# A change to a kernel

A Trainium2 kernel in Tile for eight cores. Each change is traced through the code before it is run; then its result is given, and at the end why.

## The inputs

From the reference program:

~~~python
D_MODEL = 1024
BATCH = 1
SEQ = 1024
DEPTH = 2
N_A = max(1, DEPTH // 2)
N_B = DEPTH - N_A
D_CONV = D_MODEL
CONV_K = 3
N_HEADS = 16
HEAD_DIM = D_MODEL // N_HEADS
D_ATTN = N_HEADS * HEAD_DIM
Q_BLOCK = 128
EPS = 1e-6
DEPTH_2 = 1
HEAD_DIM_2 = 64
SWA_HEADS = 8
SWA_KV_HEADS = 2
SWA_GROUP = SWA_HEADS // SWA_KV_HEADS
WINDOW = 128
DIFF_HEADS = 4
DIFF_VDIM = 2 * HEAD_DIM_2
BLOCK = 128
D_FF = 2816
CONV_WIDTH = 3
RMS_EPS = 1e-6
NEG_INF = -1e30
SWA_Q = SWA_HEADS * HEAD_DIM_2
SWA_KV = SWA_KV_HEADS * HEAD_DIM_2
DIFF_QK = DIFF_HEADS * 2 * HEAD_DIM_2
DIFF_V = DIFF_HEADS * DIFF_VDIM
IN_COLS = SWA_Q + 2 * SWA_KV + 2 * DIFF_QK + DIFF_V + 2 * D_MODEL
_drawn_inputs = setup_float32
def setup_float32(seed=0):
    out = dict(first_inputs(seed))
    for name, value in second_inputs(seed + 1).items():
        if name != "x":
            out[name + "_2"] = value
    return out
def setup_float32(seed=0):
    import zlib
    import numpy as np
    out = dict(_drawn_inputs(seed))
    spreads = {}
    factors = {'a_mod_b': 3.803,
     'a_norm_g': 3.612,
     'kv_mod_b': 8.0,
     'kv_norm_g': 8.0,
     'b_mod_b': 8.0,
     'b_norm_g': 8.0,
     'final_norm_g': 2.803,
     'norm1_g_2': 8.0,
     'swa_sinks_2': 200.0,
     'diff_subln_g_2': 45.981,
     'norm2_g_2': 8.0,
     'conv_b_2': 25.121,
     'final_g_2': 22.742}
    for name, (base, spread) in spreads.items():
        noise = np.random.default_rng([zlib.crc32(name.encode()), seed]).standard_normal(out[name].shape)
        drawn = base * np.exp(spread * noise) if base else spread * noise
        out[name] = __import__('jax').numpy.asarray(drawn.astype(out[name].dtype))
    for name, factor in factors.items():
        out[name] = (out[name] * factor).astype(out[name].dtype)
    return out
def setup_inputs():
    return {k: jnp.asarray(v).astype(jnp.bfloat16) for k, v in setup_float32(0).items()}
~~~

## The kernel

This version passes the check below. Parts that the changes do not touch are left out, as marked.

~~~python
import math
import numpy as np
import ml_dtypes
from concourse import mybir
import concourse.bass as bass
from concourse.libnrt import PhysicalAddress, logical_to_physical_core_id
from concourse.kernels.custom_comms.operand import DstId, get_peer_info, remote_transfer
from concourse.kernels.custom_comms.mesh import tile_mesh_allgather_device, tile_mesh_alltoall_device
G = [list(range(8))]
BF, F16, F32, F32R = mybir.dt.bfloat16, mybir.dt.float16, mybir.dt.float32, mybir.dt.float32r
AF = mybir.ActivationFunctionType
ALU = mybir.AluOpType
AX = mybir.AxisListType
EPS = 1e-6
# ... lines 15 to 25 left out
def _tables():
    bias = np.zeros((8, 128, 2, 256), np.float32)
# ... lines 28 to 48 left out
def kernel(tc, ins, outs):
    nc = tc.nc
    out = outs[0]
    V, S, T, P, Y = nc.vector, nc.scalar, nc.tensor, nc.gpsimd, nc.sync
# ... lines 53 to 61 left out
    with contextlib.ExitStack() as es:
        cp = es.enter_context(tc.sbuf_pool(name="const", bufs=1))
# ... lines 64 to 72 left out
        def sm():
            return ps.tile([128, 512], F32, name="psmall")
# ... lines 75 to 80 left out
        def wbig():
            return wb.tile([128, 8, 1024], BF, name="wbig")
        CH = [(0, 128), (128, 128), (256, 96)]
        rows = {}
        class Rows:
# ... lines 86 to 91 left out
            def ld(self, key, ap_, n, w=128, eng=None):
                rows[key] = (self.pp, self.used)
# ... lines 94 to 96 left out
            def spread(self):
                pv = sm()
                T.matmul(pv[:, 0:self.n], self.t[0:self.n, :], IDB[0:self.n, 0:self.n], start=True, stop=True)
                V.tensor_copy(self.pp[:], pv[:, 0:self.n])
        def col(key, n):
            t, o = rows[key]
            return t[:, o:o + n]
        def kp(t):
            return t.rearrange("(k p) -> k p", p=128)
        def kpn(t):
            return t.rearrange("(k p) n -> p k n", p=128)
# ... lines 108 to 110 left out
        def ydma(**kw):
            i = Y.dma_start(**kw)
            if gate_ins[0] is not None:
                tc.add_manual_dep(i.ins, gate_ins[0].ins.name,
                                  mybir.DependencyInfo(mybir.DependencyClass.Sync, mybir.DependencyReason.DATA),
                                  reason="prefetch window")
                gate_ins[0] = None
            return i
# ... lines 119 to 121 left out
        vac.ld("c", kp(ins["c"][0]), 8, eng=Y)
        S.dma_start(out=idb[:], in_=cst_d[:, 0, :])
        wm1 = wbig()
        Y.dma_start(out=wm1[:, :, 0:384], in_=kpn(ins["a_mod_w"][0]))
        va1.ld("ab", kp(ins["a_mod_b"][0]), 3)
        va1.ld("ag", kp(ins["a_norm_g"][0]), 8)
# ... lines 128 to 133 stand in the diff
        S.activation(tick[:], ones32[:, 0:1], AF.Silu)
        xall = hp.tile([128, 8, 1024], BF, name="hts")
        xsrc = ins["x"][0]
        def ld_x(a, b):
            ydma(out=xall[:, a:b, :], in_=xsrc[a * 128:b * 128, :].rearrange("(r p) n -> p r n", p=128))
# ... lines 139 to 141 left out
        def ld_wA(g):
            ydma(out=wA[:, :, g, :], in_=kpn(ins["a_w_in"][0][:, bass.ds(pid128 + g * 1024, 128)]))
        ld_wA(1)
        ld_wA(2)
        order = tc.manual_schedule(engines={mybir.EngineType.PE, mybir.EngineType.Activation, mybir.EngineType.DVE, mybir.EngineType.SP})
        order.__enter__()
# ... lines 148 to 150 left out
        def silu_c(j, key):
            S.activation(csl[:, j, :], col(key, 8), AF.Silu)
# ... lines 153 to 156 left out
        def modmm(dst, w, coff, n, which, bkey):
            p_ = sm()
# ... lines 159 to 163 left out
            V.tensor_tensor(dst, pr[:, :, 0], col(bkey, n), op=ALU.add)
            return V.tensor_tensor(dst, dst, pr[:, :, 1], op=ALU.add)
        def scale_of(dst, mod, gkey):
            return V.scalar_tensor_tensor(dst, mod, 1.0, col(gkey, 8), op0=ALU.add, op1=ALU.mult)
# ... lines 168 to 170 left out
        tile_mesh_allgather_device(tc, mA[:], modA[:], "R p f -> S p R f", replica_groups=G)
        mAf = mA[:].rearrange("p a b -> p (a b)")
        sA = cp.tile([128, 8], F32, name="sA")
        def ldw(src):
            t = wbig()
            for h in range(4):
                ydma(out=t[:, 2 * h:2 * h + 2, :], in_=kpn(src)[:, 2 * h:2 * h + 2, :])
# ... lines 178 to 186 stand in the diff
        def residual(px, g, xin, xout, key):
            ss = cp.tile([128, 3], F32, name="ss_" + key)
            for i, (p_, c0, c1) in enumerate(px):
                V.tensor_tensor(xout[:, c0:c1], p_, g[:, c0:c1], op=ALU.mult)
                V.tensor_tensor(xout[:, c0:c1], xout[:, c0:c1], xin[:, c0:c1], op=ALU.add)
                junk = sc.tile([128, 1024], BF, name="pt", bufs=2)
                S.activation(junk[:, c0:c1], xout[:, c0:c1], AF.Square, accum_out=ss[:, i:i + 1])
# ... lines 194 to 211 stand in the diff
            return p_
        def tables(fn, src=None):
            src_ = ones32[:, 0:1] if src is None else src
            S.activation(tick[0:src_.shape[0], :], src_, fn, scale=1.0 if src is None else 0.0)
        def modulate(dst, p_, s_, sh, k0=0, k1=8):
            for k in range(k0, k1):
                src = p_[k // 2][:, (k % 2) * 128:(k % 2) * 128 + 128]
                if (k // 2) % 2:
                    S.activation(dst[:, k, :], src, AF.Identity, bias=sh[:, k:k + 1], scale=s_[:, k:k + 1])
                else:
                    V.tensor_scalar(dst[:, k, :], src, s_[:, k:k + 1], sh[:, k:k + 1], op0=ALU.mult, op1=ALU.add)
        def hts():
            return hp.tile([128, 8, 8, 128], F16, name="hts")
        def gather(p_, specs):
# ... lines 226 to 228 left out
            with tc.collective(replica_groups=G, shared_outs=[t[:] for t in ts], sems=len(ts) * len(pcs)) as cc:
                w = []
                for (s_, sh), m_, t in zip(specs, mine, ts):
                    for (a, b) in pcs:
                        modulate(m_, p_, s_, sh, a, b)
                        sem = cc.sems[len(w)]
                        inc = cc.remote_dma_broadcast_einops(t[:, a:b], m_[:, a:b], remote_sem=sem, repeat="R p k f -> S p k R f")
                        w.append((sem, inc, t[:, a:b]))
                for sem, inc, d in w:
                    cc.wait_inc(sem, inc, acquire=[d])
            return mine, ts
        def own16():
            return sc.tile([128, 8, 128], F16, name="own16", bufs=3)
        def alltoall(pairs):
            with tc.collective(replica_groups=G, shared_outs=[d for d, _ in pairs], sems=len(pairs)) as cc:
                w = []
                for sem, (d, m_) in zip(cc.sems, pairs):
                    w.append((sem, cc.remote_dma_broadcast_einops(d, m_, remote_sem=sem, rearrange="R p S f -> S p R f"), d))
                for sem, inc, d in w:
                    cc.wait_inc(sem, inc, acquire=[d])
        def gate_rows(gcols, n, key, mul=1.0):
            p_ = sm()
            T.matmul(p_[0:n, 0:128], gcols, id32[:], start=True, stop=True)
            rws = cp.tile([n, 128], F32, name="grow_" + key)
            V.tensor_scalar(rws[:], p_[0:n, 0:128], mul, None, op0=ALU.mult)
            d = nc.dram_tensor("gdram_" + key, (n, 128), F32)
            Y.dma_start(out=d[:, :], in_=rws[:])
            return d
        def gate_load(d, i, **kw):
            t = ap.tile([128, 1024], F32, name="gbc", **(kw or dict(tag="qq", bufs=2)))
            ydma(out=t[:], in_=d[8 * i:8 * i + 8, :].rearrange("a b -> (a b)").unsqueeze(0).to_broadcast([128, 1024]))
            return t
        id16 = cp.tile([128, 128], F16, name="id16")
        V.tensor_copy(id16[:], id32[:])
# ... lines 263 to 265 left out
        def x_turn(a, b):
            for R in range(a, b):
# ... lines 268 to 271 left out
                if R % 2:
                    S.copy(xT[R // 4][:, :, R % 4, :], src)
                else:
                    V.tensor_copy(xT[R // 4][:, :, R % 4, :], src)
        def x_sq(R):
            junk = sc.tile([128, 1024], BF, name="pt", bufs=2)
            S.activation(junk[:], xall[:, R, :], AF.Square, accum_out=ssA[:, R:R + 1])
# ... lines 279 to 285 stand in the diff
            p_ = big()
            T.matmul(p_[:, 0:512], ones32[:], dg[:].rearrange("p a b -> p (a b)"), start=True, stop=True)
            S.copy(rbc[:, half * 512:half * 512 + 512], p_[:, 0:512])
        x_sq(0)
# ... lines 290 to 303 left out
        ydma(out=cst[:], in_=cst_d[:, 1:6, :])
        TRI, ONES, MSTICK, MKQ, MQK = [cst[:, i, :] for i in range(5)]
        wR = [ap.tile([128, 8, 2, 128], F32R, name="wR%d" % j, tag=t) for j, t in enumerate(("spt", "St"))]
        def w_scale(g, cuts, eng):
            for ks in cuts:
                n = ks.stop - ks.start
                eng.tensor_tensor(wR[g // 2][:, ks, g % 2, :], wA[:, ks, g, :], sA[:, ks].unsqueeze(2).to_broadcast([128, n, 128]), op=ALU.mult)
        one = (slice(0, 8),)
        w_scale(1, (slice(0, 4), slice(4, 8)), V)
        x_sq(3)
        w_scale(2, one, V)
        dg = x_rstd(0)
        bcol = cp.tile([128, 4], F32, name="bcol")
        ydma(out=wm1[:, :, 384:640], in_=kpn(ins["kv_mod_w"][:, :]))
        va2.ld("c2", kp(ins["c_2"][0]), 8, eng=Y)
        va2.ld("kvb", kp(ins["kv_mod_b"][:]), 2, eng=Y)
        ydma(out=wm1[:, :, 640:1024], in_=kpn(ins["b_mod_w"][0]))
# ... lines 321 to 387 left out
        ydma(out=xb[:], in_=xsrc[bass.ds(pid128, 128), :])
# ... lines 389 to 400 left out
        w_scale(0, one, P)
# ... lines 402 to 411 left out
        tz = rscale(pz, 0)
        tb = rscale(pb0, 0)
        dg = x_rstd(1)
        zgate(tz, cv)
        finish_y(tb, cv, 0)
        pc = in_mm(1, 1)
        x_rbc(1, dg)
# ... lines 419 to 425 left out
        tz = rscale(pz, 1)
        tb = rscale(pb1, 1)
        modB = cp.tile([128, 11], F32, name="modB")
        modmm(modB[:, 0:2], wm1, 384, 2, 0, "kvb")
# ... lines 430 to 436 stand in the diff
        with tc.collective(replica_groups=G, shared_outs=[mB[:], yr[:]], sems=2) as cc:
            n0 = cc.remote_dma_broadcast_einops(mB[:], modB[:], remote_sem=cc.sems[0], repeat="R p f -> S p R f")
            n1 = cc.remote_dma_broadcast_einops(yr[:], y16[:], remote_sem=cc.sems[1], rearrange="R p S f -> S p R f")
            cc.wait_inc(cc.sems[1], n1, acquire=[yr[:]])
            cc.wait_inc(cc.sems[0], n0, acquire=[mB[:]])
# ... lines 442 to 447 left out
        scale_of(s2[:], mADf[:, 32:40], "n2")
# ... lines 449 to 452 left out
        order.__exit__(None, None, None)
        order = tc.manual_schedule(engines={mybir.EngineType.PE, mybir.EngineType.SP})
        order.__enter__()
        warm(10)
        px = rp_tiles()
        for p_, c0, c1 in px:
            for k in range(8):
                i = T.matmul(p_, yr[:, k, :], w_aout[:, k, c0:c1], start=k == 0, stop=k == 7)
                if c0 + k == 0:
                    after(i)
                    w_z = ldw(qzw[:, 1024:2048])
        x1 = ap.tile([128, 1024], F32, name="x1")
        ss = residual(px, gA, xb, x1, "b")
        warm(8)
        p_ = norm_T(x1, root(ss, "b"))
        (hb, hk), (HB, HK) = gather(p_, [(sB, mBBf[:, 0:8]), (sKV, mKVf[:, 0:8])])
        order.__exit__(None, None, None)
        order = tc.manual_schedule(engines={mybir.EngineType.PE, mybir.EngineType.Activation, mybir.EngineType.SP})
        order.__enter__()
        qst_t = ap.tile([128, 2, 1024], F16, name="qst_t", tag="qq", bufs=2)
        kst_t = ap.tile([128, 2, 1024], F16, name="kst_t", tag="qq", bufs=2)
        qst = [qst_t[:, h, :] for h in range(2)]
# ... lines 475 to 482 left out
        def up_halves(w, H):
            p_ = [sm(), sm()]
# ... lines 485 to 489 left out
        zraw = f4k()
        gall = gate_rows(gcol[:], 24, "m")
        def z_half(half):
            p_ = sm()
# ... lines 494 to 496 left out
            V.tensor_scalar(zraw[:, half * 512:half * 512 + 512], p_[:], 0.5, None, op0=ALU.mult)
        z_half(0)
        pq = up_halves(wB[:, :, 0, :], HB)
        for h in range(2):
            a = slice(64 * h, 64 * h + 64)
            for b in range(2):
                S.activation(qst[h][64 * b:64 * b + 64, 0:512], pq[0][a, :], AF.Copy, scale=0.125)
# ... lines 504 to 509 stand in the diff
            for n in range(2):
                o = slice(n * 512, n * 512 + 512)
                S.copy(kst[h][a, o], pk[n][a, :])
                got_k = V.tensor_tensor(kst[h][b, o], pk[n][a, :], kst[h][a, o], op=ALU.subtract)
        after(got_k)
        gB = gate_load(gall, 0, tag="t4b")
        fng = ap.tile([128, 1024], BF, name="fng", tag="fng")
# ... lines 517 to 527 stand in the diff
        spt = [ap.tile([128, OFF[8]], BF, name="spt", tag="spt"), hp.tile([128, OFF[8]], BF, name="hts")]
        St = [ap.tile([128, OFF[8]], BF, name="St", tag="St"), hp.tile([128, OFF[8]], BF, name="hts")]
        vst = [ap.tile([128, 8, 128], F16, name="vst%d" % h, tag="t2%s" % "ab"[h]) for h in range(2)]
        def pieces(c0):
# ... lines 532 to 537 left out
        def strip(c0):
            return (big(), 0) if c0 < 512 else (sm(), 512)
        def qk(h, kb):
# ... lines 541 to 547 left out
            S.activation(spt[h][:, OFF[kb]:OFF[kb + 1]], pzt[:, c0 - z0:1024 - z0], AF.Softplus)
        def sums(h):
            s_, t_ = spt[h], St[h]
            for kb in range(6, -1, -1):
                if kb == 6:
                    V.tensor_copy(t_[:, OFF[6] + 128:OFF[7]], s_[:, OFF[7]:OFF[8]])
                else:
                    V.tensor_copy(t_[:, OFF[kb] + 128:OFF[kb] + 256], s_[:, OFF[kb + 1]:OFF[kb + 1] + 128])
                    V.tensor_tensor(t_[:, OFF[kb] + 256:OFF[kb + 1]], s_[:, OFF[kb + 1] + 128:OFF[kb + 2]],
                                    t_[:, OFF[kb + 1] + 128:OFF[kb + 2]], op=ALU.add)
        def v_fill():
            for half in range(2):
                p_ = sm()
                for k in range(8):
                    T.matmul(p_[:], wB[:, k, 2, :], HK[:, k, 4 * half:4 * half + 4, :].rearrange("p a b -> p (a b)"), start=k == 0, stop=k == 7)
                    if k % 2:
                        yield
                V.tensor_copy(vT[:, 1 + half * 512:513 + half * 512], p_[:])
            for half in range(2):
# ... lines 567 to 569 left out
                p_ = sm()
                for k in range(4):
                    T.matmul(p_[:, k * 128:(k + 1) * 128], vd[:, k * 128:(k + 1) * 128], id32[:], start=True, stop=True)
                    if k % 2:
                        yield
                p4 = p_[:].rearrange("p (k f) -> p k f", k=4)
                ks = slice(4 * half, 4 * half + 4)
                for h in range(2):
# ... lines 578 to 594 stand in the diff
        for h in range(2):
            for kb in range(8):
                qk(h, kb)
                next(fill, None)
# ... lines 599 to 603 left out
        tables(AF.Exp)
        wi = ins["w_in_2"][0]
# ... lines 606 to 617 left out
        Y.dma_start(out=wV[:, :, 128:192], in_=dsl(kvh + 640, 64))
        sink = cp.tile([128, 1], BF, name="sink")
        Y.dma_start(out=sink[:], in_=ins["swa_sinks_2"][:, :].to_broadcast([128, 1]))
        lpt = cp.tile([128, 4, 64], BF, name="lpt")
# ... lines 622 to 627 stand in the diff
        def suffix(h, kb):
            c0 = 128 * kb
            pf, z0 = strip(c0)
            for (s_, e_) in pieces(c0):
                t_ = max(s_, c0 + 128)
                T.matmul(pf[:, s_ - z0:e_ - z0], TRI, spt[h][:, OFF[kb] + s_ - c0:OFF[kb] + e_ - c0], start=True, stop=t_ >= e_)
                if t_ < e_:
                    T.matmul(pf[:, t_ - z0:e_ - z0], ONES, St[h][:, OFF[kb] + t_ - c0:OFF[kb] + e_ - c0], start=False, stop=True)
            pt = sc.tile([128, 1024], F16, name="pP", tag="f2k", bufs=3)
            S.activation(pt[:, c0:1024], pf[:, c0 - z0:1024 - z0], AF.Exp, scale=-1.0)
            return pt
        def weigh(h, kb, pt):
            c0 = 128 * kb
            if kb == 0:
                pos[h] = [sm(), sm()]
            for (s_, e_) in pieces(c0):
                hf = s_ // 512
                T.matmul(pos[h][hf][:, s_ - 512 * hf:e_ - 512 * hf], vst[h][:, kb, :], pt[:, s_:e_], start=kb == 0, stop=kb == 3 + 4 * hf)
                if kb == 3 + 4 * hf:
                    a, b = slice(64 * h, 64 * h + 64), slice(64 - 64 * h, 128 - 64 * h)
                    p_ = pos[h][hf]
                    V.tensor_copy(lo[a, hf * 512:hf * 512 + 512], p_[b, :])
                    for qb in range(4 * hf, 4 * hf + 4):
                        o = (qb % 4) * 128
                        og_i[0] = V.scalar_tensor_tensor(og[a, qb, :], p_[a, o:o + 128], vT[a, 128 * qb + 128:128 * qb + 129],
                                               lo[a, qb * 128:qb * 128 + 128], op0=ALU.add, op1=ALU.add)
# ... lines 654 to 659 left out
        for t in todo:
            weigh(*t)
        szT = ap.tile([128, 8, 128], F16, name="szT", tag="t2c")
        zth = f4k()
# ... lines 664 to 676 stand in the diff
        for p_, c0, c1 in px:
            for k in range(8):
                T.matmul(p_, oz[:, k, :], w_bout[:, k, c0:c1], start=k == 0, stop=k == 7)
        x2p, xw = f4k(), f4k()
        ss = cp.tile([128, 2, 3], F32, name="ss_c")
# ... lines 682 to 703 stand in the diff
        sgt = ap.tile([128, 2, 1024], F16, name="sgt", tag="t4b")
        sg = [sgt[:, j, :] for j in range(2)]
        def gate_mm(w):
            pgs = []
            for half in range(2):
                pg = sm()
# ... lines 710 to 715 left out
        def gate_act(j, pgs):
            for half in range(2):
                S.activation(sg[j][:, half * 512:half * 512 + 512], pgs[half][:], AF.Tanh, scale=0.5)
        gate_act(0, gate_mm(w_ga))
        qkd = ap.tile([128, 2, 1024], F16, name="qkd", tag="qq", bufs=2)
        qks = ap.tile([128, 2, 1024], F16, name="qks", tag="qq", bufs=2)
        qd, kd = qkd[0:67, 0, :], qkd[0:67, 1, :]
        qs, ks = qks[0:65, 0, :], qks[0:65, 1, :]
        va = ap.tile([128, 8, 129], F16, name="va", tag="t2c")
        vs = ap.tile([128, 8, 65], F16, name="vs")
        P.memset(qd[64:67, :], 1.0)
        P.memset(qd[64:65, :], 0.0)
        P.memset(ks[64:65, :], 1.0)
        P.memset(qs[64:65, :], 0.0)
        P.memset(va[:, :, 128:129], 1.0)
        P.memset(vs[:, :, 64:65], 1.0)
        Y.dma_start(out=kd[64:67, :], in_=aug_d[bass.ds(pid, 1), :, :].rearrange("a t f -> (a t) f"))
        pk = up_halves(wK, H2)
        after(S.copy(kd[0:64, 0:512], pk[0][0:64, :]))
        w_o2 = ldw(ins["w_out_2"][0])
        wU = wp.tile([128, 8, 704], BF, name="wU", tag="wA")
        wu = ins["w_up_2"][0]
# ... lines 738 to 743 stand in the diff
        pq = up_halves(wQ, H2)
        S.activation(qd[0:64, 0:512], pq[0][0:64, :], AF.Copy, scale=0.125)
        V.tensor_scalar(qd[0:64, 512:1024], pq[1][0:64, :], 0.125, None, op0=ALU.mult)
        S.activation(qs[0:64, 0:512], pq[0][64:128, :], AF.Copy, scale=0.125)
        V.tensor_scalar(qs[0:64, 512:1024], pq[1][64:128, :], 0.125, None, op0=ALU.mult)
        sinkf = cp.tile([128, 1], F32, name="sinkf")
        V.tensor_copy(sinkf[:], sink[:])
# ... lines 751 to 754 left out
        V.reduce_sum(lps[:], lpr[:], axis=AX.X)
        S.activation(lps[:], lps[:], AF.Exp)
        lam_init = 0.8 - 0.6 * math.exp(0.0)
        nlam = cp.tile([128, 1], F32, name="nlam")
# ... lines 759 to 765 stand in the diff
        def v_block(R):
            pvv = sm()
            for k in range(8):
                T.matmul(pvv[:, 0:192], H2[:, k, R, :], wV[:, k, :], start=k == 0, stop=k == 7)
            if R < 5:
                S.copy(va[:, R, 0:128], pvv[:, 0:128])
                S.copy(vs[:, R, 0:64], pvv[:, 128:192])
# ... lines 773 to 775 left out
        def max_diff(n):
            c1 = 128 * (n + 1)
            pt_ = big() if c1 > 512 else sm()
            for s_ in range(0, c1, 512):
                e_ = min(c1, s_ + 512)
                d = e_ == c1
                T.matmul(pt_[:, s_:e_], qd[:, n * 128:c1], kd[:, s_:e_], start=True, stop=not d)
                if d:
                    T.matmul(pt_[:, c1 - 128:c1], IDB, MQK, start=False, stop=True)
            V.reduce_max(mxd[:, n:n + 1], pt_[:, 0:c1], axis=AX.X)
        def max_swa(n2):
            pt_ = sm()
            for j in range(2):
                n = 2 * n2 + j
                o = j * 256
                if n == 0:
                    T.matmul(pt_[:, o + 128:o + 256], qs[0:64, 0:128], ks[0:64, 0:128], start=True, stop=False)
                    T.matmul(pt_[:, o + 128:o + 256], IDB, bt[:, 0, 128:256], start=False, stop=True)
                else:
                    T.matmul(pt_[:, o:o + 256], qs[0:64, n * 128:n * 128 + 128], ks[0:64, n * 128 - 128:n * 128 + 128], start=True, stop=False)
                    T.matmul(pt_[:, o:o + 256], IDB, bt[:, 0, :], start=False, stop=True)
            if n2 == 0:
                V.reduce_max(mxs[:, 0:1], pt_[:, 128:256], axis=AX.X)
                V.reduce_max(mxs[:, 1:2], pt_[:, 256:512], axis=AX.X)
            else:
                V.reduce_max(mxs[:, 2 * n2:2 * n2 + 2], pt_[:].rearrange("p (a b) -> p a b", b=256), axis=AX.X)
        def put_max(j, dst):
            pm = [sm(), sm()]
            for n in range(8):
                T.matmul(pm[n // 4][0:1, (n % 4) * 128:(n % 4) * 128 + 128], m16[:, j, n:n + 1], id16[:], start=True, stop=True)
            V.tensor_copy(dst[64:65, 0:512], pm[0][0:1, :])
            S.copy(dst[64:65, 512:1024], pm[1][0:1, :])
        for n in range(7, -1, -1):
            max_diff(n)
# ... lines 810 to 823 stand in the diff
        psw = []
        pod = [None]
        def exp_diff(n):
# ... lines 827 to 833 left out
            S.activation(pda[:, OFF[n]:OFF[n + 1]], pe[:, c0 - z0:1024 - z0], AF.Exp)
        def av_diff(n):
            if n % 2 == 0:
                pod[0] = sm()
            po2 = pod[0][:, (n % 2) * 256:(n % 2) * 256 + 129]
            for kb in range(n + 1):
                T.matmul(po2, pda[:, OFF[kb] + (n - kb) * 128:OFF[kb] + (n - kb) * 128 + 128], va[:, kb, :], start=kb == 0, stop=kb == n)
            if n % 2:
                pv2 = pod[0][:].rearrange("p (a b) -> p a b", a=2)
                rl = sc.tile([128, 4], F32, name="rl")
                V.reciprocal(rl[:, 0:2], pv2[:, :, 128])
                V.tensor_tensor(aod[:, n - 1:n + 1, :], pv2[:, :, 0:128], rl[:, 0:2].unsqueeze(2).to_broadcast([128, 2, 128]), op=ALU.mult)
        def exp_swa(g):
            pe = big()
            for n in range(4 * g, 4 * g + 4):
                c0, o = 128 * n, (n % 4) * 256
                w = 256 if n < 7 else 128
                T.matmul(pe[:, o:o + w], ks[:, c0:c0 + 128], qs[:, c0:c0 + w], start=True, stop=False)
                T.matmul(pe[:, o:o + w], IDB, bt[:, 1, 0:w], start=False, stop=True)
            w = 1024 if g == 0 else 896
            t = sc.tile([128, 1024], F16, name="pP", tag="f2k", bufs=3)
            S.activation(t[:, 0:w], pe[:, 0:w], AF.Exp)
            psw.append(t)
        def av_swa(g):
            p_ = sm()
# ... lines 859 to 868 left out
            V.tensor_tensor(rl[:], p4[:, :, 64], esk[:, 4 * g:4 * g + 4], op=ALU.add)
            V.reciprocal(rl[:], rl[:])
            V.tensor_tensor(aos[:, 4 * g:4 * g + 4, :], p4[:, :, 0:64], rl[:].unsqueeze(2).to_broadcast([128, 4, 64]), op=ALU.mult)
# ... lines 872 to 877 stand in the diff
            if len(todo) > 1:
                kind, n = todo.pop(0)
                (av_diff if kind == "d" else av_swa)(n)
        av_diff(7)
        ars = ap.tile([128, 8, 64], F16, name="ars")
        ard = ap.tile([128, 8, 128], F16, name="ard", tag="t3b")
        alltoall([(ars[:], aos[:]), (ard[:], aod[:])])
        g1 = gate_load(gall, 1)
        g2 = gate_load(gall, 2)
# ... lines 887 to 894 stand in the diff
        sq = sc.tile([128, 4, 128], F32, name="f2k", bufs=3)
        V.tensor_tensor(sq[:], od[:], od[:], op=ALU.mult)
        s4 = cp.tile([128, 4], F32, name="s4")
        V.reduce_sum(s4[:], sq[:], axis=AX.X)
# ... lines 899 to 912 stand in the diff
            p_ = sm()
            for n in range(4):
                for k in range(4):
                    T.matmul(p_[:, n * 128:(n + 1) * 128], w_br[:, 4 * j + k, half * 512 + n * 128:half * 512 + (n + 1) * 128], aT[:, 4 * j + k, :],
                             start=k == 0, stop=k == 3)
            return p_
        for half in range(2):
            hs = slice(half * 512, half * 512 + 512)
            V.scalar_tensor_tensor(t1[:, hs], sg[0][:, hs], 1.0, branch(0, half)[:], op0=ALU.add, op1=ALU.mult)
        pd = sm()
        for j in range(4):
            T.matmul(pd[:, j * 128:j * 128 + 128], odn[:, j, :], id16[:], start=True, stop=True)
        V.tensor_scalar(aT[:, 4:8, :].rearrange("p a b -> p (a b)"), pd[:], subg[:, 0:1], None, op0=ALU.mult)
        for half in range(2):
            hs = slice(half * 512, half * 512 + 512)
            V.scalar_tensor_tensor(t2[:, hs], sg[1][:, hs], 1.0, branch(1, half)[:], op0=ALU.add, op1=ALU.mult)
            V.tensor_tensor(mT[:, 4 * half:4 * half + 4, :].rearrange("p a b -> p (a b)"), t1[:, hs], t2[:, hs], op=ALU.add)
        px = rp_tiles()
        for kh, c in ((0, 0), (0, 1), (1, 0), (0, 2), (1, 1), (1, 2)):
            for p_, c0, c1 in px[c:c + 1]:
                for k in range(4 * kh, 4 * kh + 4):
                    T.matmul(p_, mT[:, k, :], w_o2[:, k, c0:c1], start=k == 0, stop=k == 7)
        order.__exit__(None, None, None)
        order = tc.manual_schedule(engines={mybir.EngineType.PE, mybir.EngineType.SP})
        order.__enter__()
        x3 = ap.tile([128, 1024], F32, name="x3", tag="x1")
        ss = residual(px, g1, x2, x3, "f")
        wdv = ins["w_down_2"][0].rearrange("(r q) n -> q r n", r=8)
        wD = []
        for o, w in CH:
            t = wbig()
            for h in range(2):
                Y.dma_start(out=t[0:w, 4 * h:4 * h + 4, :], in_=wdv[o:o + w, 4 * h:4 * h + 4, :])
            wD.append(t)
# ... lines 947 to 957 stand in the diff
            pa = big()
            pg = [sm()[:], sm()[:]] if ci < 2 else None
            if ci == 0:
                jobs = [(pa[:, 0:512], o, 0), (pa[:, 512:1024], o, 1), (pg[0], 352 + o, 0), (pg[1], 352 + o, 1)]
# ... lines 962 to 965 left out
            else:
                for half in range(2):
                    up_mm(pa[0:w, half * 512:half * 512 + 512], wU[:, :, o:o + w], (H3,), half)
            af = ap.tile([128, 1026], F32, name="af", tag="St")
            V.memset(af[0:w, 0:2], 0.0)
            S.copy(af[0:w, 2:1026], pa[0:w, :])
            cw = col("cw%d" % ci, 3)
            cb = col("cb%d" % ci, 1)
            cv = f4k()
            V.tensor_scalar(cv[0:w, :], af[0:w, 0:1024], cw[0:w, 0:1], None, op0=ALU.mult)
            V.scalar_tensor_tensor(cv[0:w, :], af[0:w, 1:1025], cw[0:w, 1:2], cv[0:w, :], op0=ALU.mult, op1=ALU.add)
            V.scalar_tensor_tensor(cv[0:w, :], af[0:w, 2:1026], cw[0:w, 2:3], cv[0:w, :], op0=ALU.mult, op1=ALU.add)
            ge = f4k()
            S.activation(ge[0:w, :], cv[0:w, :], AF.Gelu, bias=cb[0:w, :])
# ... lines 980 to 985 left out
            if w < 128:
                V.memset(y2[w:128, :, :], 0.0)
            for half in range(2):
# ... lines 989 to 995 stand in the diff
            p_, c0, c1 = px[c]
            w = CH[ci][1]
# ... lines 998 to 1009 stand in the diff
                dst = phys[0]
                masks = [get_peer_info(p_, dst).peer_dma_mask for p_ in phys]
                r = arm.logical % 8
                for c, sem in zip(hv, cc.sems):
                    cc.remote_dma_fused([remote_transfer(dst_ids=[DstId(rid=dst.rid, pnc=dst.pnc)], dma_engine_mask=masks[r],
                                                         remote_sem=sem.sem, src=ob[:, c], dst=oa[:, r, c])])
                if r == 0:
                    for c, sem in zip(hv, cc.sems):
                        cc.wait_inc(sem, sum(bin(m).count("1") for m in masks), acquire=[oa[:, :, c]])
        for c in hv:
            Y.dma_start(out=out[0].rearrange("(r p) n -> p r n", p=128)[:, :, c], in_=oa[:, :, c])
        order.__exit__(None, None, None)
~~~

## The check

Each version is built for the chip and then run in the instruction-level simulator with its race detector on. The run must end, and the outputs must be finite and agree with the reference within bounds. A version can fail by a data race, a semaphore race, a deadlock, NaN or inf, wrong values, a read of memory that it has not written, or a refusal by the build. The simulator fills memory that was never written with NaN and refuses most reads of bytes that still belong to an earlier tile. Tile gives a tile its slot at its first write; tiles of one tag take their slots in the order in which the code first writes them, while other ready work may be reordered; a deadlock over slots is found when the kernel is built.

## Change 1, to the kernel above

~~~diff
--- before.py
+++ after.py
@@ -128,6 +128,8 @@
         va1.ld("acw", ins["a_conv_w"][0], 3)
         id32 = cp.tile([128, 128], F32, name="id32")
         S.dma_start(out=id32[:], in_=id32_d[:, :])
+        id32x = cp.tile([128, 128], F32, name="id32x")
+        V.tensor_scalar(id32x[:], id32[:], 32.0, None, op0=ALU.mult)
         tick = cp.tile([128, 1], F32, name="tick")
         ones32 = cp.tile([128, 128], F32, name="ones32")
         V.memset(ones32[:], 1.0)
@@ -178,9 +180,7 @@
             return t
         def rstd_of(ss, n, w=1, key="x"):
             t = cp.tile([128, w], F32, name="rs_" + key)
-            V.tensor_scalar(t[:], ss, 1.0 / n, EPS, op0=ALU.mult, op1=ALU.add)
-            S.activation(t[:], t[:], AF.Sqrt)
-            V.reciprocal(t[:], t[:])
+            P.tensor_scalar(t[:], ss, n * EPS, -0.5, op0=ALU.add, op1=ALU.pow)
             return t
         def rp_tiles():
             return [(sm()[:, 0:c1 - c0], c0, c1) for c0, c1 in ((0, 512), (512, 768), (768, 1024))]
@@ -194,18 +194,12 @@
             return ss
         def root(ss, key):
             t = cp.tile([128, 2], F32, name="rt_" + key)
-            V.tensor_tensor(t[:, 0:1], ss[:, 0:1], ss[:, 1:2], op=ALU.add)
-            V.tensor_scalar(t[:, 0:1], t[:, 0:1], 1.0 / 1024, EPS, op0=ALU.mult, op1=ALU.add)
-            S.activation(t[:, 1:2], ss[:, 2:3], AF.Sqrt, scale=1.0 / 1024, bias=t[:, 0:1])
+            V.scalar_tensor_tensor(t[:, 0:1], ss[:, 0:1], 1024 * EPS, ss[:, 1:2], op0=ALU.add, op1=ALU.add)
+            P.tensor_scalar(t[:, 1:2], ss[:, 2:3], t[:, 0:1], -0.5, op0=ALU.add, op1=ALU.pow)
             return t[:, 1:2]
-        def rstd2(ss, key):
-            t = root(ss, key)
-            V.reciprocal(t, t)
-            return t
         def norm_T(x_, rt):
             d_ = sc.tile([128, 128], F32, name="dgr", tag="pt", bufs=2)
-            V.reciprocal(rt, rt)
-            V.tensor_scalar(d_[:], id32[:], rt, None, op0=ALU.mult)
+            V.tensor_scalar(d_[:], id32[:], rt, 32.0, op0=ALU.mult, op1=ALU.mult)
             p_ = [sm() for _ in range(4)]
             for k in range(8):
                 T.matmul(p_[k // 2][:, (k % 2) * 128:(k % 2) * 128 + 128], x_[:, k * 128:(k + 1) * 128], d_[:], start=True, stop=True)
@@ -279,7 +273,7 @@
         def x_rstd(half):
             rA = rstd_of(ssA[:, 4 * half:4 * half + 4], 1024, 4, "a%d" % half)
             dg = sc.tile([128, 4, 128], F32, name="f2k", bufs=3)
-            V.tensor_tensor(dg[:], id32[:].unsqueeze(1).to_broadcast([128, 4, 128]),
+            V.tensor_tensor(dg[:], id32x[:].unsqueeze(1).to_broadcast([128, 4, 128]),
                             rA[:].unsqueeze(2).to_broadcast([128, 4, 128]), op=ALU.mult)
             return dg
         def x_rbc(half, dg):
@@ -430,7 +424,6 @@
         modmm(modB[:, 2:5], wm1, 640, 3, 0, "bb")
         modmm(modB[:, 5:11], wm2, 0, 6, 1, "adb")
         zgate(tz, cv)
-        tables(AF.Sqrt, tz[:, 0:1])
         finish_y(tb, cv, 1)
         mB = cp.tile([128, 8, 11], F32, name="mB")
         yr = ap.tile([128, 8, 128], F16, name="yr", tag="t4b")
@@ -504,6 +497,7 @@
                 got_q = V.tensor_scalar(qst[h][64 * b:64 * b + 64, 512:1024], pq[1][a, :], 0.125, None, op0=ALU.mult)
         after(got_q)
         ld_wB(2, kvw, 1024)
+        tables(AF.Softplus, qst_t[:, 1, 0:1])
         pk = up_halves(wB[:, :, 1, :], HK)
         for h in range(2):
             a, b = slice(64 * h, 64 * h + 64), slice(64 - 64 * h, 128 - 64 * h)
@@ -517,11 +511,6 @@
         ydma(out=fng[:], in_=ins["final_norm_g"][:].unsqueeze(0).to_broadcast([128, 1024]))
         w_bout = ldw(ins["b_w_out"][0])
         w_ga = ldw(ins["w_in_2"][0][:, 2304:3328])
-        w_gd = ldw(ins["w_in_2"][0][:, 3328:4352])
-        w_br = wbig()
-        ydma(out=w_br[:, 0:4, :], in_=kpn(ins["w_branch_swa_2"][0]))
-        ydma(out=w_br[:, 4:8, :], in_=kpn(ins["w_branch_diff_2"][0]))
-        tables(AF.Softplus)
         OFF = [0]
         for kb in range(8):
             OFF.append(OFF[-1] + 1024 - 128 * kb)
@@ -578,17 +567,17 @@
                     a, b = slice(64 * h, 64 * h + 64), slice(64 - 64 * h, 128 - 64 * h)
                     V.tensor_copy(vst[h][:, ks, a], p4[:, :, a])
                     V.tensor_tensor(vst[h][:, ks, b], p4[:, :, a], vst[h][:, ks, a], op=ALU.subtract)
-        def z_fill():
-            p_ = sm()
-            for n in range(4):
+        def z_fill(p_, ns):
+            for n in ns:
                 for k in range(8):
                     T.matmul(p_[:, n * 128:(n + 1) * 128], w_z[:, k, 512 + n * 128:512 + (n + 1) * 128], hb[:, k, :], start=k == 0, stop=k == 7)
                 if n < 3:
                     yield
-            V.tensor_scalar(zraw[:, 512:1024], p_[:], 0.5, None, op0=ALU.mult)
+            if 3 in ns:
+                V.tensor_scalar(zraw[:, 512:1024], p_[:], 0.5, None, op0=ALU.mult)
         def fills():
             yield from v_fill()
-            yield from z_fill()
+            yield from z_fill(sm(), range(4))
         fill = fills()
         next(fill)
         next(fill)
@@ -622,6 +611,7 @@
         Y.dma_start(out=lpt[:], in_=ins["diff_lambda_2"][:, :, :].to_broadcast([128, 4, 64]))
         bt = cp.tile([128, 2, 256], BF, name="bt")
         Y.dma_start(out=bt[:], in_=bias_d[bass.ds(pid, 1), :, :, :].rearrange("a p t f -> (a p) t f"))
+        w_gd = ldw(ins["w_in_2"][0][:, 3328:4352])
         og = ap.tile([128, 8, 128], F16, name="og", tag="t3a")
         lo = f4k()
         pos, og_i = {}, [None]
@@ -664,13 +654,12 @@
         S.activation(zth[:], zraw[:], AF.Tanh)
         sz_i = V.scalar_tensor_tensor(szT[:].rearrange("p a b -> p (a b)"), zth[:], 1.0, zraw[:], op0=ALU.add, op1=ALU.mult)
         tc.add_manual_dep(sz_i.ins, og_i[0].ins.name, mybir.DependencyInfo(mybir.DependencyClass.NoSync, mybir.DependencyReason.DATA), reason="behind the last output")
-        tables(AF.Sqrt, zth[:, 0:1])
         order.__exit__(None, None, None)
         orx = ap.tile([128, 8, 128], F16, name="orx", tag="t3b")
         tile_mesh_alltoall_device(tc, orx[:], og[:], replica_groups=G)
         oz = own16()
         V.tensor_tensor(oz[:], orx[:], szT[:], op=ALU.mult)
-        order = tc.manual_schedule(engines={mybir.EngineType.PE, mybir.EngineType.SP})
+        order = tc.manual_schedule(engines={mybir.EngineType.PE, mybir.EngineType.Activation, mybir.EngineType.DVE, mybir.EngineType.SP})
         order.__enter__()
         warm(14)
         px = rp_tiles()
@@ -682,22 +671,20 @@
         for i, (p_, c0, c1) in enumerate(px):
             V.tensor_tensor(x2p[:, c0:c1], p_, gB[:, c0:c1], op=ALU.mult)
             V.tensor_tensor(x2p[:, c0:c1], x2p[:, c0:c1], x1[:, c0:c1], op=ALU.add)
-            (V if i else P).tensor_tensor(xw[:, c0:c1], x2p[:, c0:c1], fng[:, c0:c1], op=ALU.mult)
+            (P if i == 1 else V).tensor_tensor(xw[:, c0:c1], x2p[:, c0:c1], fng[:, c0:c1], op=ALU.mult)
             for j, t in enumerate((x2p, xw)):
                 junk = sc.tile([128, 1024], BF, name="pt", bufs=2)
                 S.activation(junk[:, c0:c1], t[:, c0:c1], AF.Square, accum_out=ss[:, j, i:i + 1])
         rr = cp.tile([128, 4], F32, name="rr")
         V.reduce_sum(rr[:, 0:2], ss[:], axis=AX.X)
-        V.tensor_scalar(rr[:, 0:1], rr[:, 0:1], 1.0 / 1024, EPS, op0=ALU.mult, op1=ALU.add)
-        V.tensor_scalar(rr[:, 2:3], rr[:, 0:1], EPS, None, op0=ALU.mult)
-        S.activation(rr[:, 1:2], rr[:, 1:2], AF.Sqrt, scale=1.0 / 1024, bias=rr[:, 2:3])
-        S.activation(rr[:, 3:4], rr[:, 0:1], AF.Sqrt)
+        V.tensor_scalar(rr[:, 2:3], rr[:, 0:1], EPS, 1024 * EPS * EPS, op0=ALU.mult, op1=ALU.add)
+        P.tensor_scalar(rr[:, 1:2], rr[:, 1:2], rr[:, 2:3], -0.5, op0=ALU.add, op1=ALU.pow)
+        P.tensor_scalar(rr[:, 3:4], rr[:, 0:1], 1024 * EPS, -0.5, op0=ALU.add, op1=ALU.pow)
         warm(12)
         p_ = norm_T(xw, rr[:, 1:2])
         (h2,), (H2,) = gather(p_, [(s1, mADf[:, 0:8])])
-        V.reciprocal(rr[:, 3:4], rr[:, 3:4])
         x2 = ap.tile([128, 1024], F32, name="x2", tag="t4a")
-        V.tensor_scalar(x2[:], xw[:], rr[:, 3:4], None, op0=ALU.mult)
+        V.tensor_scalar(x2[:], xw[:], rr[:, 3:4], 32.0, op0=ALU.mult, op1=ALU.mult)
         order.__exit__(None, None, None)
         order = tc.manual_schedule(engines={mybir.EngineType.PE, mybir.EngineType.Activation, mybir.EngineType.SP})
         order.__enter__()
@@ -738,6 +725,9 @@
         for j in range(2):
             Y.dma_start(out=wU[:, :, 352 * j:352 * j + 352],
                         in_=wu[:, bass.ds(pid * 352 + 2816 * j, 352)].rearrange("(k p) n -> p k n", p=128))
+        w_br = wbig()
+        ydma(out=w_br[:, 0:4, :], in_=kpn(ins["w_branch_swa_2"][0]))
+        ydma(out=w_br[:, 4:8, :], in_=kpn(ins["w_branch_diff_2"][0]))
         V.tensor_copy(kd[0:64, 512:1024], pk[1][0:64, :])
         S.copy(ks[0:64, 0:512], pk[0][64:128, :])
         V.tensor_copy(ks[0:64, 512:1024], pk[1][64:128, :])
@@ -759,7 +749,7 @@
         V.tensor_tensor(nlam[:], lps[:, 1:2], lps[:, 0:1], op=ALU.subtract)
         V.tensor_scalar(nlam[:], nlam[:], -lam_init, None, op0=ALU.add)
         subg = cp.tile([128, 1], F32, name="subg")
-        V.tensor_scalar(subg[:], col("sub", 1), 1.0 - lam_init, None, op0=ALU.mult)
+        V.tensor_scalar(subg[:], col("sub", 1), (1.0 - lam_init) * math.sqrt(128.0), None, op0=ALU.mult)
         mxd = cp.tile([128, 8], F32, name="mxd")
         mxs = cp.tile([128, 8], F32, name="mxs")
         m16 = cp.tile([128, 2, 8], F16, name="m16")
@@ -810,14 +800,12 @@
             if n > 2:
                 v_block(7 - n)
         V.tensor_scalar(m16[:, 0, :], mxd[:], -1.0, None, op0=ALU.mult)
-        for n2 in range(4):
+        for n2 in range(2):
             max_swa(n2)
         put_max(0, qd)
-        V.tensor_scalar(mxs[:], mxs[:], sinkf[:, 0:1], None, op0=ALU.max)
-        V.tensor_scalar(m16[:, 1, :], mxs[:], -1.0, None, op0=ALU.mult)
-        put_max(1, qs)
+        for n2 in range(2, 4):
+            max_swa(n2)
         esk = cp.tile([128, 8], F32, name="esk")
-        S.activation(esk[:], m16[:, 1, :], AF.Exp, bias=sinkf[:, 0:1])
         aod = ap.tile([128, 8, 128], F16, name="aod", tag="t3a")
         aos = ap.tile([128, 8, 64], F16, name="aos")
         pda = ap.tile([128, OFF[8]], F16, name="pda", tag="spt")
@@ -872,6 +860,11 @@
         todo = []
         for kind, n in (("d", 0), ("d", 1), ("d", 2), ("s", 0), ("d", 3), ("d", 4), ("s", 1), ("d", 5), ("d", 6), ("d", 7)):
             (exp_diff if kind == "d" else exp_swa)(n)
+            if (kind, n) == ("d", 0):
+                V.tensor_scalar(mxs[:], mxs[:], sinkf[:, 0:1], None, op0=ALU.max)
+                V.tensor_scalar(m16[:, 1, :], mxs[:], -1.0, None, op0=ALU.mult)
+                put_max(1, qs)
+                S.activation(esk[:], m16[:, 1, :], AF.Exp, bias=sinkf[:, 0:1])
             if (kind, n) in (("d", 2), ("s", 0), ("d", 3)):
                 v_block({("d", 2): 5, ("s", 0): 6, ("d", 3): 7}[kind, n])
             todo.append((kind, n))
@@ -887,8 +880,13 @@
         order.__exit__(None, None, None)
         order = tc.manual_schedule(engines={mybir.EngineType.PE, mybir.EngineType.Activation, mybir.EngineType.DVE, mybir.EngineType.SP})
         order.__enter__()
-        tables(AF.Sqrt, pda[:, OFF[8] - 1:OFF[8]])
         pgd = gate_mm(w_gd)
+        aT = ap.tile([128, 8, 128], F16, name="aT", tag="t2a")
+        oaf = ars[:].rearrange("p a b -> p (a b)")
+        pa = sm()
+        for j in range(4):
+            T.matmul(pa[:, j * 128:j * 128 + 128], oaf[:, j * 128:j * 128 + 128], id16[:], start=True, stop=True)
+        S.copy(aT[:, 0:4, :].rearrange("p a b -> p (a b)"), pa[:])
         arv = ard[:].rearrange("p (h m) f -> p h m f", m=2)
         od = sc.tile([128, 4, 128], F32, name="f2k", bufs=3)
         V.scalar_tensor_tensor(od[:], arv[:, :, 1, :], nlam[:, 0:1], arv[:, :, 0, :], op0=ALU.mult, op1=ALU.add)
@@ -899,14 +897,8 @@
         r4 = rstd_of(s4[:], 128, 4, "e")
         odn = ap.tile([128, 4, 128], F16, name="odn", tag="t2b")
         V.tensor_tensor(odn[:], od[:], r4[:].unsqueeze(2).to_broadcast([128, 4, 128]), op=ALU.mult)
-        aT = ap.tile([128, 8, 128], F16, name="aT", tag="t2a")
-        oaf = ars[:].rearrange("p a b -> p (a b)")
-        pa = sm()
-        for j in range(4):
-            T.matmul(pa[:, j * 128:j * 128 + 128], oaf[:, j * 128:j * 128 + 128], id16[:], start=True, stop=True)
-        S.copy(aT[:, 0:4, :].rearrange("p a b -> p (a b)"), pa[:])
         gate_act(1, pgd)
-        tables(AF.Sqrt, sg[1][:, 1023:1024])
+        tables(AF.Gelu, sg[1][:, 1023:1024])
         t1, t2 = f4k(), f4k()
         mT = own16()
         def branch(j, half):
@@ -947,11 +939,12 @@
         fg = ap.tile([128, 1024], BF, name="fg", tag="fng")
         Y.dma_start(out=fg[:], in_=ins["final_g_2"][:].unsqueeze(0).to_broadcast([128, 1024]))
         warm(10)
+        V.tensor_scalar(fg[:], fg[:], 32.0, None, op0=ALU.mult)
         p_ = norm_T(x3, root(ss, "f"))
         warm(6)
         (h3,), (H3,) = gather(p_, [(s2, mADf[:, 24:32])])
         oa = hp.tile([128, 8, 1024], BF, name="hts")
-        P.memset(oa[:], 0.0)
+        V.memset(oa[:], 0.0)
         yrs = []
         y2a = ap.tile([128, 3, 8, 128], BF, name="y2a", tag="spt")
         for ci, (o, w) in enumerate(CH):
@@ -989,7 +982,6 @@
                 V.tensor_tensor(y2[0:w, 4 * half:4 * half + 4, :].rearrange("p a b -> p (a b)"), ge[0:w, half * 512:half * 512 + 512], pg[half][0:w, :], op=ALU.mult)
             tile_mesh_alltoall_device(tc, y2a[:, ci], y2[:], replica_groups=G)
             yrs.append(y2a[:, ci])
-        tables(AF.Sqrt, ge[0:96, 0:1])
         px = rp_tiles()
         seq = [(ci, k, c) for ci in range(2) for k in range(8) for c in range(3)] + [(2, k, c) for c in range(3) for k in range(8)]
         for ci, k, c in seq:
@@ -998,12 +990,12 @@
             T.matmul(p_, yrs[ci][0:w, k, :], wD[ci][0:w, k, c0:c1], start=ci + k == 0, stop=ci + k == 9)
         x4 = f4k()
         ss = residual(px, g2, x3, x4, "g")
-        r6 = rstd2(ss, "g")
+        r6 = root(ss, "g")
         ob = ap.tile([128, 1024], BF, name="ob", tag="xb")
-        hv = [slice(0, 512), slice(512, 1024)]
+        hv = [slice(0, 256), slice(256, 640), slice(640, 1024)]
         for c in hv:
             V.scalar_tensor_tensor(ob[:, c], x4[:, c], r6, fg[:, c], op0=ALU.mult, op1=ALU.mult)
-        with tc.collective(replica_groups=G, shared_outs=[oa[:]], sems=2) as cc:
+        with tc.collective(replica_groups=G, shared_outs=[oa[:]], sems=3) as cc:
             for arm in tc.SwitchCoreId([mybir.EngineType.Pool]):
                 base = arm.logical - arm.logical % 8
                 phys = [PhysicalAddress.from_phys(int(logical_to_physical_core_id(base + r, arm.node_id_4)), node_id=arm.pa.node_id) for r in range(8)]
~~~

### Trace

1. The hunks in order.
   - `id32x` = 32·id32, new const tile [128,128] F32 (512 bytes a partition), written by V.
   - `rstd_of` becomes one Pool op, add then pow −0.5.
   - `root` becomes a V op and a Pool pow; `rstd2` goes; `norm_T` drops its reciprocal and gains ×32.
   - `x_rstd` uses `id32x`.
   - The `Sqrt` table warmers go; `Softplus` moves and reads `qst_t`; a `Gelu` warmer replaces one.
   - `w_gd` and `w_br` (tag wbig) load later.
   - `z_fill` takes its bank and range.
   - The section of x2p puts Activation and DVE in manual order; `xw` piece 1 goes to Pool in place of piece 0; `rr` is rescaled.
   - `subg` gains √128; `max_swa`, `put_max(1, qs)` and `esk` move.
   - The `aT` block moves up; `fg` is scaled by 32; `oa` is zeroed by V; the output has three slices and three semaphores.

2. Scale of `rstd_of`. The old value is (ss/n + EPS)^−0.5. The new is (ss + n·EPS)^−0.5, smaller by √n. For `x_rstd`, n = 1024 and √n = 32, which `id32x` restores in `dg`; `rA` has no other printed reader. For `r4`, n = 128; `odn` is smaller by 11.31, and `pd` times `subg[:, 0:1]` restores it by `math.sqrt(128.0)`. `aT[:, 0:4]` does not take `subg` and comes from `ars`, which is unscaled. The values agree.

3. Scale of `root`. V writes t0 = ss0 + 1024·EPS + ss1, then Pool writes t1 = (ss2 + t0)^−0.5, which is rstd/32. Readers: `norm_T(x1, ...)` and `norm_T(x3, ...)` multiply by 32.0 and no longer invert. `r6 = root(ss, "g")` meets `fg` times 32, a power of two and so exact in bf16. The `fg` scaling follows the `fg` DMA and precedes the `ob` ops, with the RAW edges tracked. No caller of `rstd2` remains in the printed lines.

4. Scale of `rr`. Old: rr0 = s0/1024 + EPS, rr2 = EPS·rr0, rr1 = sqrt(s1/1024 + rr2). Times 1024 inside the root: s1 + EPS·s0 + 1024·EPS². New `rr[:, 2:3]` is EPS·s0 + 1024·EPS² with rr0 now raw s0; rr1 adds it to s1. rr3 = (s0 + 1024·EPS)^−0.5, and `x2` multiplies by 32. All match, and rr1 is read as s1 before its in-place overwrite by the same op.

5. Are the Pool operands legal? `ssA`, `s4`, `ss_*` and `rr` are SBUF tiles; none is PSUM, which the Trainium skill's PSUM page closes to GpSimd. The pointer scalars `t[:, 0:1]` and `rr[:, 2:3]` are F32 [128,1]. The outputs are F32 SBUF. Whether `pow` is accepted on this engine the Trainium skill does not say; a residue of doubt stays. Bases are positive because EPS is added before the power, so no NaN arises. The Pool ops read columns that V or S wrote, with generated waits across engines.

6. Could Pool deadlock behind collective waits? The pow for rr1 feeds `norm_T`, which feeds `gather`; it is traced before the collective and depends on nothing after it. rr3 depends on `rr[:, 0:1]` only. `r4` follows the alltoall that supplies `ard`. `r6` precedes the final collective. Pool is outside the manual lists, so its order follows dependencies. No cycle appears.

7. Manual DVE order in the x2p section. Code order on V: per piece x2p mul, add, xw (pieces 0 and 2), then `reduce_sum`, `rr2`, `d_`, modulate, `x2`. Piece 1's xw is on Pool and needs only V's two ops already issued. S runs six Squares in code order; the `pt` tag has two buffers, and each junk tile is dead after its Square, so the third reuses the first without needing later work. `d_` is the next tile of that tag, after the Squares. Every wait points backwards, so this order can finish.

8. `tables(AF.Softplus, qst_t[:, 1, 0:1])` reads column 0 of all 128 partitions. At h = 1, b = 0 and b = 1 write `qst[1][0:64, 0:512]` and `[64:128, 0:512]`, and the line stands after both loops. The Gelu warmer reads `sg[1][:, 1023:1024]`, written by `gate_act(1, pgd)` at half = 1 the line before. Both sources are written and finite, and scale 0.0 makes the input zero.

9. wbig order. Old: w_z, w_bout, w_ga, w_gd, w_br, w_o2, wD0..2. New: w_z, w_bout, w_ga, w_gd, w_o2, w_br, wD0..2. The pool depth is left out. Does any SP load wait on work behind itself? If four slots rotate: w_gd takes the fourth; w_o2 waits for w_z (ended by the z matmuls); w_br for w_bout (the px matmuls before); wD0 for w_ga, wD1 for w_gd, wD2 for w_o2, all read by PE before the wD readers. With three slots, w_gd waits for w_z, whose last reader is `z_fill`, which needs no later SP load in the printed lines. The `after` gate at `kd` is still consumed by `w_o2`, the next `ydma`. First readers: `gate_mm(w_gd)` and `branch`, both later. Closed.

10. `z_fill(sm(), range(4))`: the argument is evaluated when `v_fill` is exhausted, as the old `sm()` was; `3 in range(4)` holds, so `zraw[:, 512:1024]` is written once.

11. Max and exp. `max_swa` 0, 1, then `put_max(0, qd)`, then 2, 3: all eight `mxs` columns are written before the `max` with the sink. That group now follows `exp_diff(0)`, which reads qd and kd, not `mxs` or qs. `put_max(1, qs)` writes row 64 before the first `exp_swa(0)`, the fourth trip. `max_swa` reads rows 0:64 only. Does `put_max` compete with an open `pod` bank? At ("d", 0) `todo` is still empty and no `av_diff` has run, so no half-filled bank is held. `esk` is written before `av_swa` reads it; the sink bias is `sinkf`, written earlier. Good on each trip.

12. `aT` moved. PE order before and after is pgd matmuls then `pa` matmuls; sm tiles keep their order. S does the `aT` copy, then `gate_act(1)`. Tags t2a and t2b held `vst`, last read by `weigh` long before. The later `aT[:, 4:8]` write is disjoint.

13. Output. Slices 0:256, 256:640, 640:1024 cover 1024 once; `ob` pieces are computed for each before sending. Three semaphores zip with three slices, each wait counts the same mask sum for its own semaphore, and `acquire` names its own columns. No increments are shared. V's memset of `oa` precedes the collective that lists `oa[:]` in `shared_outs`; its slot order in tag hts is unchanged, and V is outside that section's manual list, so it is not pinned in front of work that frees the slot.

14. Weighing. The algebra closes everywhere, every moved tile is written before its read, and the slot orders loosen. The only growth is 512 bytes a partition, with the total unavailable. The riskiest new access is the Pool `pow` with an SBUF pointer scalar; its operand placement is closed by `ss` coming from `accum_out` into const tiles, while acceptance of the operation is not shown. The forecast is a pass.

Verdict before the run: it passes the check (chance of passing: 80 in 100).

### Result

The version was refused by the build.

~~~text
AssertionError: tensor_scalar on nc.gpsimd: op0=add and op1=pow must each be one of bypass, add, subtract, mult, max, min, is_equal, is_gt, is_ge, is_le, is_lt, the Pool engine's TENSOR_SCALAR op set (neuron-cc: NCC_IXCG966 "Instruction engine check failed (Pool)"; a bit-vector op pair is a Vector-engine-only form there, NCC_IBIR766). not_equal and the bit-vector ops run on nc.vector.tensor_scalar; divide, pow, mod and abs_max on neither engine's tensor_scalar
~~~

## Trying a fix

Step 5 left this open: it doubted whether `pow` is accepted on Pool. The message names `op0=add` and `op1=pow` on `nc.gpsimd`'s `tensor_scalar`, and says that `pow` runs on neither engine's `tensor_scalar`. Four printed instructions have it, in `rstd_of`, `root` and twice for `rr`; all need another inverse root.

~~~diff
--- before.py
+++ after.py
@@ -181,5 +181,7 @@
         def rstd_of(ss, n, w=1, key="x"):
             t = cp.tile([128, w], F32, name="rs_" + key)
-            P.tensor_scalar(t[:], ss, n * EPS, -0.5, op0=ALU.add, op1=ALU.pow)
+            V.tensor_scalar(t[:], ss, n * EPS, None, op0=ALU.add)
+            S.activation(t[:], t[:], AF.Sqrt)
+            V.reciprocal(t[:], t[:])
             return t
         def rp_tiles():
@@ -196,5 +198,6 @@
             t = cp.tile([128, 2], F32, name="rt_" + key)
             V.scalar_tensor_tensor(t[:, 0:1], ss[:, 0:1], 1024 * EPS, ss[:, 1:2], op0=ALU.add, op1=ALU.add)
-            P.tensor_scalar(t[:, 1:2], ss[:, 2:3], t[:, 0:1], -0.5, op0=ALU.add, op1=ALU.pow)
+            S.activation(t[:, 1:2], ss[:, 2:3], AF.Sqrt, bias=t[:, 0:1])
+            V.reciprocal(t[:, 1:2], t[:, 1:2])
             return t[:, 1:2]
         def norm_T(x_, rt):
@@ -679,6 +682,9 @@
         V.reduce_sum(rr[:, 0:2], ss[:], axis=AX.X)
         V.tensor_scalar(rr[:, 2:3], rr[:, 0:1], EPS, 1024 * EPS * EPS, op0=ALU.mult, op1=ALU.add)
-        P.tensor_scalar(rr[:, 1:2], rr[:, 1:2], rr[:, 2:3], -0.5, op0=ALU.add, op1=ALU.pow)
-        P.tensor_scalar(rr[:, 3:4], rr[:, 0:1], 1024 * EPS, -0.5, op0=ALU.add, op1=ALU.pow)
+        V.tensor_scalar(rr[:, 3:4], rr[:, 0:1], 1024 * EPS, None, op0=ALU.add)
+        S.activation(rr[:, 1:2], rr[:, 1:2], AF.Sqrt, bias=rr[:, 2:3])
+        V.reciprocal(rr[:, 1:2], rr[:, 1:2])
+        S.activation(rr[:, 3:4], rr[:, 3:4], AF.Sqrt)
+        V.reciprocal(rr[:, 3:4], rr[:, 3:4])
         warm(12)
         p_ = norm_T(xw, rr[:, 1:2])
~~~

Add, `Sqrt` and `reciprocal` give the same scaled values, so the factors 32 and √128 still hold, and every form is one the passing kernel already used. In the manual sections each new wait points to an earlier line in code order. No tile is added. The refusal came while the kernel was being written out, so it may hide a later one: the space for `id32x`, a left-out caller of `rstd2`, or a slot wait among the moved weights. A pass is likelier. Chance of passing: 80 in 100.

The patched version passed the check.

The run confirms that the build now accepts the kernel and that its values agree; the patched version was not run on a chip. The patch cures the fault for the check. It gives up the Pool inverse roots. "Every form" is too wide: the passing kernel's biased `Sqrt` had `scale=1.0 / 1024`. No hunk was tested alone.

## Why change 1 failed

The rule comes from the build's message: `op0` and `op1` are each tested against the op set of that instruction on that engine, and the place and dtype of the operands do not enter. `add` is in the set that the message lists and `pow` is not. Before the change the printed roots were safe because they ran as a `Sqrt` activation followed by `V.reciprocal`, and no printed Pool instruction took a power.

On a chip. The build refuses this version, so no program exists and nothing reaches a chip.

The trace in hindsight. Step 5 raised the right doubt and did not settle it. It kept "a residue of doubt" about `pow`, and otherwise checked only that operands lay in SBUF, that pointer scalars and outputs were F32, that bases were positive, and that waits across engines are generated. Step 14 again named the Pool `pow` the riskiest new access, said that its acceptance "is not shown", and forecast a pass at 80.

The printed code gave ground for more weight. The kernel before the change took every printed root through `S.activation(..., AF.Sqrt)`, and every printed inverse through `V.reciprocal`. Its printed direct Pool compute was `tensor_tensor` and `memset`, so no printed line showed `pow`, or any `tensor_scalar`, on Pool. Four calls rested on one unproven op. That is a reason for doubt; the rule itself stands in the message.

The scales found in steps 2 to 4 hold for the patched version too: it keeps the smaller roots, and with them the factors √1024 = 32 and √128. The run showed no second fault.

To carry over. When a change moves arithmetic to another engine or gives an instruction a new op, check each op against that engine's op set for that instruction, apart from operand memory and dtype. By the message `pow` runs in `tensor_scalar` on neither Pool nor Vector, so moving the four instructions to `V` unchanged would not have been a fix.
